# A change to a kernel

A Trainium2 kernel in raw Bass. Each change is traced through the code before it is run; then its result is given, and at the end why.

## The inputs

From the reference program:

~~~python
D_MODEL = 2048
BATCH = 1
SEQ = 512
DEPTH = 1
CHUNK = 64
EPS = 1e-6
SSM_WIDTH = D_MODEL // 4
SSM_GROUP = 16
SSM_GROUPS = SSM_WIDTH // SSM_GROUP
SSM_STATE = 64
MLSTM_WIDTH = D_MODEL - SSM_WIDTH
MLSTM_HEADS = 4
MLSTM_HEAD_DIM = MLSTM_WIDTH // MLSTM_HEADS
CONV_WIDTH = 4
PEER_HEADS = 8
PEER_QUERY_DIM = 256
PEER_NKEYS = 128
PEER_TOPK = 16
PEER_EXPERTS = PEER_NKEYS * PEER_NKEYS
PEER_TOKEN_BLOCK = 128
IN_SPLITS = (SSM_WIDTH, MLSTM_WIDTH, MLSTM_WIDTH, MLSTM_HEADS, MLSTM_HEADS, D_MODEL, D_MODEL)
IN_WIDTH = sum(IN_SPLITS)
IN_OFFSETS = tuple(int(o) for o in np.cumsum(IN_SPLITS)[:-1])
kernel_name = 'hybrid_s5_mlstm_peer_block'
~~~

The reference program's inputs, by name, type and shape:

~~~text
x: float32 [1, 512, 2048]
norm1_g: float32 [1, 2048]
w_in: float32 [1, 2048, 7688]
lam_re: float32 [1, 32, 64]
lam_im: float32 [1, 32, 64]
log_dt: float32 [1, 32]
b_re: float32 [1, 32, 64, 16]
b_im: float32 [1, 32, 64, 16]
c_re: float32 [1, 32, 16, 64]
c_im: float32 [1, 32, 16, 64]
d_skip: float32 [1, 512]
w_glu: float32 [1, 512, 4096]
conv_w: float32 [1, 4, 1536]
conv_b: float32 [1, 1536]
w_q: float32 [1, 4, 384, 384]
w_k: float32 [1, 4, 384, 384]
w_v: float32 [1, 4, 384, 384]
b_i: float32 [1, 4]
b_f: float32 [1, 4]
mh_gain: float32 [1, 1536]
mlstm_skip: float32 [1, 1536]
w_mlstm_out: float32 [1, 1536, 2048]
w_out: float32 [1, 2048, 2048]
norm2_g: float32 [1, 2048]
w_query: float32 [1, 2048, 2048]
key1: float32 [1, 8, 128, 128]
key2: float32 [1, 8, 128, 128]
expert_u: float32 [1, 16384, 2048]
expert_v: float32 [1, 16384, 2048]
norm_f_g: float32 [2048]
~~~

## The kernel

This version passes the check below. Parts that the changes do not touch are left out, as marked.

~~~python
from contextlib import ExitStack
import numpy as np
import concourse.bass as bass
from concourse import mybir
ALU = mybir.AluOpType
ACT = mybir.ActivationFunctionType
AX_X = mybir.AxisListType.X
F32 = mybir.dt.float32
F32R = mybir.dt.float32r
I32 = mybir.dt.int32
U32 = mybir.dt.uint32
P = 128
T = 512
D = 2048
KC = D // P
SSM_W, ML_W, HEADS, HD = 512, 1536, 4, 384
SC, MC, HC = SSM_W // P, ML_W // P, HD // P
TB = T // P
STATE, GROUP, GROUPS = 64, 16, 32
PH, NKEY, TOPK = 8, 128, 16
EPS = 1e-6
UNIT = 2048
U_SSM, U_XM, U_Z, U_GA, U_GB = 0, 4, 16, 28, 44
U_GLU, U_QKV, U_YB, U_WO = 60, 68, 76, 92
U_HEAD = 108
U_FILL = U_HEAD + 6 * PH
U_HOT = U_FILL + 4
GROUPS_E = 32
TD = T - P
BLOCKS = TD // 32
N_UP = 4 * GROUPS_E
N_FILL, N_HOT = 4 * PH, 4 * PH + 4
N_PLAIN = N_HOT + 4 * BLOCKS
U_PLAIN = U_HOT + 4 * BLOCKS
U_DOWN = U_FILL + N_UP - N_FILL
EARLY = GROUPS_E
U_PAIR = U_DOWN + 4 * (EARLY - 1)
N_STREAM = U_PAIR + 8 * (GROUPS_E - EARLY) + 4
GROUPS_D = GROUPS_E // 2
SLOTS = PH * TOPK
FIN_V = 11
TE = TD - P
G1 = 9
G2 = GROUPS_D - G1
J1 = 8 * G1
FIRST_COPIES = N_PLAIN // 4
BATCH1 = 32
def _counts(total, *parts):
    starts, at = [], 0
    for size, times in parts:
        for _ in range(times):
            starts.append((at, min(size, total - at)))
            at += starts[-1][1]
    assert at == total, at
    return starts
SLOTS1 = _counts(SLOTS, (3, N_UP - N_PLAIN - 8 + 4), (2, 4))
# ... lines 57 to 63 stand in the diff
    return 16 * sum(size for _, size in ALL_BATCHES[b % 2:b + 1:2])
def _batch_of(batches, s):
    return next(b for b, (s0, size) in enumerate(batches) if s0 <= s < s0 + size)
O_GLU, O_QKV, O_YB, O_WO, O_UP = 60, 92, 132, 148, 164
V_G1, V_G2, V_GF, V_DSKIP, V_CW, V_CB, V_GAIN, V_SKIP = 0, 16, 32, 48, 52, 100, 112, 124
V_LRE, V_LIM, V_LDT, V_BI, V_BF, N_VEC = 136, 152, 168, 184, 185, 186
LOG2E, LN2_HI, LN2_LO = 1.4426950408889634, 0.693359375, -2.12194440e-4
ROUND = 12582912.0
HALF_PI = (1.5703125, 4.837512969970703125e-4, 7.54978995489188216e-8)
NEG_BIG = -3.0e38
S5_STEPS, ML_STEPS, PK_STEPS, PICK_STEPS = 99, 14, 73, 70
def build(nc, a, out_d):
    ctx = ExitStack()
    with ctx:
        base = (nc.sbuf_base + 63) // 64 * 64
        room = nc.sbuf_usable_end - base
        def S(name, shape, dt, kb):
            size = 4 * int(np.prod(shape[1:]))
            assert kb * 1024 + size <= room, (name, kb * 1024 + size, room)
            return nc.alloc_sbuf_tensor_at(name, shape, dt, offset=base + int(kb * 1024))
        def sem(name):
            return ctx.enter_context(nc.semaphore(name))
        raw = S("raw", [P, 2, UNIT], F32, 0)
        whi = S("whi", [P, 2, UNIT], F32R, 16)
        wlo = S("wlo", [P, 2, UNIT], F32R, 32)
        vec = S("vec", [P, N_VEC], F32, 202)
        ones = S("ones", [P, P], F32, 202.75)
        ones_r = S("ones_r", [P, P], F32R, 203.25)
        ident = S("ident", [P, P], F32, 203.75)
        tri = S("tri", [P, P], F32, 204.25)
        iota = S("iota", [P, P], F32, 204.75)
        rs = S("rs", [P, T], F32, 205.25)
        sq = S("sq", [P, 2, T], F32, 176)
        ms = S("ms", [P, T], F32, 180)
        nt = S("nt", [P, T], F32, 182)
        xt = S("xt", [P, 2, T], F32, 184)
        sqf = S("sqf", [P, 2, T], F32, 192)
        sq_sum = S("sq_sum", [P, T], F32, 200)
        hn_hi = S("hn_hi", [P, KC, T], F32R, 48)
        hn_lo = S("hn_lo", [P, KC, T], F32R, 80)
        x = S("x", [P, KC, T], F32, 112)
        uT = S("uT", [P, SC, T], F32, 144)
        stage = S("stage", [P, 2, T], F32, 152)
        cp = S("cp", [P, 2, 16, 32], F32, 156)
        craw = S("craw", [P, 2, 16, 32], F32, 160)
        wif = S("wif", [P, KC, 64], F32, 164)
        ust = S("ust", [P, SC, 2, T], F32R, 184)
        sk = S("sk", [P, 4, T], F32R, 144)
        b_raw = S("b_raw", [P, 4, 2, P], F32, 164)
        bk = S("bk", [P, 4, 2, P], F32R, 164)
        b_hi = S("b_hi", [P, 4, 2, P], F32R, 140)
        cc = S("cc", [P, 2, 4, 32], F32, 169)
        pc = S("pc", [P, 2, 9, 4], F32, 170)
        rc = S("rc", [P, 8], F32, 170.5)
        cw = S("cw", [P, 40, 16], F32, 171)
        stab = S("stab", [P, 2, 16, 32], F32, 160)
        ptab = S("ptab", [P, 2, 9, 16], F32, 174)
        gt = S("gt", [P, 4, T], F32, 184)
        gout = S("gout", [P, 3, T], F32, 192)
        tab = S("tab", [P, 2, 2, T], F32, 112)
        bus = S("bus", [P, 2, T], F32, 120)
        rin = S("rin", [P, 2, T], F32, 124)
        wst = S("wst", [P, 2, T], F32, 128)
        rout = S("rout", [P, 2, T], F32, 132)
        dtmp = S("dtmp", [P, 2, T], F32, 136)
        ptmp = S("ptmp", [P, 2, T], F32, 140)
        uc = S("uc", [P, T], F32, 198)
        xcs = S("xcs", [P, 2, 2, T], F32R, 120)
        xms = S("xms", [P, 2, 2, T], F32R, 132)
        cv = S("cv", [P, 2, T], F32, 128)
        y_hi = S("y_hi", [P, SC, T], F32R, 176)
        y_lo = S("y_lo", [P, SC, T], F32R, 184)
        sgt = S("sgt", [P, 2, T], F32, 112)
        vt = S("vt", [P, 2, T], F32, 116)
        sa = S("sa", [P, 2, T], F32, 132)
        xc_hi = S("xc_hi", [P, MC, T], F32R, 48)
        xc_lo = S("xc_lo", [P, MC, T], F32R, 72)
        q_hi = S("q_hi", [P, HC, T], F32R, 96)
        q_lo = S("q_lo", [P, HC, T], F32R, 102)
        k_hi = S("k_hi", [P, HC, T], F32R, 108)
# ... lines 144 to 206 left out
        idx_f = S("idx_f", [P, 4, SLOTS], F32, 88)
        tok = S("tok", [P, 1], F32, 90)
        idx_v = S("idx_v", [P, 4, SLOTS], U32, 92)
        idx_e = S("idx_e", [P, SLOTS], U32, 94)
        gate3 = S("gate3", [P, SLOTS], F32, 94.5)
        el = S("el", [P, SLOTS], F32, 95)
        ac = S("ac", [P, SLOTS], F32, 95.5)
# ... lines 214 to 219 left out
        idx_v1 = S("idx_v1", [P, SLOTS], U32, 90.5)
        idx_e1 = S("idx_e1", [P, SLOTS], U32, 91)
        gate1 = S("gate1", [P, SLOTS], F32, 91.5)
        el1 = S("el1", [P, SLOTS], F32, 88)
        ac1 = S("ac1", [P, SLOTS], F32, 88.5)
# ... lines 225 to 314 left out
        def _(sp):
# ... lines 316 to 346 left out
            for g in range(GROUPS_D - 1):
                for v in range(8):
# ... lines 349 to 354 left out
                    if v % 2 == 1 and g + 2 < GROUPS_D:
                        sp.wait_ge(gated_done, 8 * g + 8 + v)
                        nb = (BLOCKS if g + 2 >= G1 else TE // 32) // 4
# ... lines 358 to 361 left out
                    nt_ = TD if g + 1 >= G1 else TE
# ... lines 363 to 376 left out
        def _(pool):
# ... lines 378 to 535 left out
                pool.tensor_tensor(wlo[:, nk, :], raw[:, nk, :], whi[:, nk, :].bitcast(F32), ALU.subtract)\
                    .then_inc(lo_done, 1)
            pool.wait_ge(proj_free, O_UP)
            pool.dma_start(h2_d, h2[:]).then_inc(h2_copied, 16)
            pool.wait_ge(khi_done, 1)
            pool.wait_ge(lo_done, U_HEAD + 4)
            pool.tensor_tensor(key_lo, key_raw[:], key_hi.bitcast(F32), ALU.subtract).then_inc(klo_done, 1)
            def indices(hd):
                for r in range(2):
                    pool.wait_ge(eq_done, 2 * hd + r + 1)
                    for tb in range(TB):
                        e = eqs[r][:, tb * TOPK:(tb + 1) * TOPK, :]
                        last = pool.tensor_tensor(
                            e, e, i12[:, r, tb, :].unsqueeze(1).to_broadcast([P, TOPK, TOPK]), ALU.mult)
                    last.then_inc(eqm_done, 1)
            def head_lo(hd, units):
                for n in units:
                    next_lo(U_HEAD // 2 + 3 * hd + n // 2, n % 2)
            head_lo(0, range(3, 6))
            with pool.Fori(1, PH) as hd:
                head_lo(hd, (0, 1))
                indices(hd - 1)
                head_lo(hd, (2, 3, 4, 5))
            next_lo(U_FILL // 2, 0)
            indices(PH - 1)
            for jj in (1, 2, 3):
                next_lo((U_FILL + jj) // 2, jj % 2)
            ups_flat = up_d.rearrange("n p (t o) -> (n p t) o", o=1)
            ups1_flat = up1_d[0:J1].rearrange("n p (t o) -> (n p t) o", o=1)
            gg_src = g_d.rearrange("n i (g j) t -> g i n (j t)", j=8)
            def activation1(s):
                if s >= SLOTS:
                    return
                b = _batch_of(BATCHES1, s)
                if b >= 2 and s == BATCHES1[b][0]:
                    pool.wait_ge(ac_done, b - 1)
                pool.indirect_dma_start(el1[:, s:s + 1], None, ups1_flat,
                                        bass.IndirectOffsetOnAxis(ap=idx_e1[:, s:s + 1], axis=0))\
                    .then_inc(el_in[b % 2], 16)
            def rows1(s):
                if s >= 4:
                    pool.wait_ge(acc_done, s - 3)
                pool.indirect_dma_start(gv1[s % 4][:], None, ev_d,
                                        bass.IndirectOffsetOnAxis(ap=idx_v1[:, s:s + 1], axis=0),
                                        bounds_check=J1 * P - 1, oob_is_err=False).then_inc(gv_in[s % 4], 16)
            pool.wait_ge(small_done, 2)
            for k in range(2):
                pool.wait_ge(up_out[k], _up_count(J1 // 2))
            for s in range(2 * BATCH1):
                activation1(s)
            pool.wait_ge(hot_used, 8 + 16 * BLOCKS)
            for b in range(2):
                pool.wait_ge(gst_out[b], 16 * (BLOCKS // 2))
            pool.wait_ge(ev_out, 16 * N_UP)
            for s in range(4):
                rows1(s)
            pool.dma_start(gg[:, 0, 0:TE // 32, :], gg_src[0][:, 0:TE // 32, :]).then_inc(g_in, 16)
            for s in range(4, SLOTS):
                rows1(s)
                activation1(s - 4 + 2 * BATCH1)
            pool.wait_ge(acc_done, SLOTS)
            def load_residual(q):
                pool.dma_start(h2[:, 4 * q:4 * q + 4, :], h2_d[:, 4 * q:4 * q + 4, :]).then_inc(h2_copied, 16)
            pool.wait_ge(proj_done, O_UP + N_UP)
            def activation(s):
                if s >= SLOTS:
                    return
                b = _batch_of(SLOTS2, s)
                if s == SLOTS2[b][0]:
                    pool.wait_ge(ac_done, NB1 + b - 1)
                pool.indirect_dma_start(el[:, s:s + 1], None, ups_flat,
                                        bass.IndirectOffsetOnAxis(ap=idx_e[:, s:s + 1], axis=0))\
                    .then_inc(el_in[(NB1 + b) % 2], 16)
            def rows(s):
                if s >= 3:
                    pool.wait_ge(acc_done, SLOTS + s - 2)
                pool.indirect_dma_start(gv[s % 3][:], None, ev_d,
                                        bass.IndirectOffsetOnAxis(ap=idx_v[:, 0, s:s + 1], axis=0))\
                    .then_inc(gv_in[s % 3], 16)
            for s in range(3):
                rows(s)
            for k in range(2):
                pool.wait_ge(up_out[k], _up_count(N_UP // 2))
            lead = SLOTS2[1][0] + SLOTS2[1][1]
            for s in range(lead):
                activation(s)
            for s in range(3, SLOTS):
                rows(s)
                activation(s - 3 + lead)
                if s >= 12 and s % 8 == 4 and s < 44:
                    load_residual((s - 12) // 8)
            pool.wait_ge(gated_done, N_UP)
            pool.memset(sq_sum[:], 0.0).then_inc(qsum_done, 1)
            for d in range(KC - 4):
                add_square(1, d, sqf, d % 2)
            pool.wait_ge(small_done, 3)
            for d in range(FIN_V, KC):
                pool.wait_ge(hg_done, d - FIN_V + 1)
                pool.tensor_tensor(fin[:, d, :], hg[:, d - FIN_V, :], rs[:], ALU.mult).then_inc(finp_done, 1)
        @block.scalar
        def _(act):
            def met():
                act.wait_ge(const_done, 4)
            def split_hi(m, k, free=None):
                act.wait_ge(raw_in[k], 16 * m + 16)
                if free is not None:
                    act.wait_ge(*free)
                act.activation(whi[:, k, :], raw[:, k, :], ACT.Copy).then_inc(hi_done, 1)
            def next_hi(m, k, free):
                nm, nk = (m, 1) if k == 0 else (m + 1, 0)
                split_hi(nm, nk, free)
            def root(r):
                act.wait_ge(ms_done, r + 1)
                act.activation(rs[:], ms[:], ACT.Abs_reciprocal_sqrt).then_inc(rt_done, 1)
            act.wait_ge(const_done, 4)
            act.activation(ones_r[:], ones[:], ACT.Copy).then_inc(const_done, 1)
            g1 = vec[:, V_G1:V_G1 + KC]
            act.wait_ge(vec_in, 16)
            for d in range(KC):
                p = d // 2
                if d % 4 == 0:
                    act.wait_ge(x_in[d // 4], 16)
                act.activation(hn_hi[:, d, :], x[:, d, :], ACT.Copy, scale=g1[:, d:d + 1]).then_inc(ahi_done, 1)
                if p >= 2 and d % 2 == 0:
                    act.wait_ge(ssq_done, 2 * p - 2)
                act.activation((sq, sqf)[p % 2][:, d % 2, :], x[:, d, :], ACT.Square).then_inc(sq_done, 1)
                if d == 3:
                    split_hi(0, 0)
            split_hi(0, 1)
            root(0)
            split_hi(1, 0, (proj_done, 1))
            split_hi(1, 1, (proj_done, 2))
            split_hi(2, 0, (proj_done, 3))
            for d in range(KC):
                act.wait_ge(xn_done, d + 1)
                if d < KC - 1:
                    act.wait_ge(u3_done, d + 1)
                else:
                    act.wait_ge(proj_done, SC)
                act.activation(hn_hi[:, d, :], x[:, d, :], ACT.Copy).then_inc(ahi_done, 1)
            act.wait_ge(proj_free, SC)
            def spilled(m, k, func):
                next_hi(m, k, (proj_done, 2 * m + k))
                act.wait_ge(proj_done, 2 * m + k + 1)
                act.wait_ge(stage_out[k], 16 * (m - U_Z // 2))
                act.activation(stage[:, k, :], mm[k][:], func).then_inc(proj_free, 1)
                act.wait_ge(proj_free, 2 * m + k + 1)
                act.dma_start(spill[2 * m + k - U_Z], stage[:, k, :]).then_inc(stage_out[k], 16)
            def conv_high(n, k):
                act.wait_ge(cv_done, n + 1)
                act.activation(cv[:, k, :], cv[:, k, :], ACT.Silu).then_inc(silu_done, 1)
                met()
                act.wait_ge(silu_done, n + 1)
                act.wait_ge(xc_out[k], 16 * (n // 2))
                act.activation(xcs[:, k, 0, :], cv[:, k, :], ACT.Copy).then_inc(xchi_done, 1)
            def mlstm_tile(m, k, first=False):
                n = 2 * (m - U_XM // 2) + k
                next_hi(m, k, (proj_done, 2 * m + k))
                if not first:
                    conv_high(n - 1, 1 - k)
                act.wait_ge(proj_done, 2 * m + k + 1)
                act.wait_ge(xm_out[k], 16 * (m - U_XM // 2))
                act.activation(stage[:, k, :], mm[k][:], ACT.Copy).then_inc(xmhi_done, 1)
                act.activation(xms[:, k, 0, :], mm[k][:], ACT.Copy).then_inc(proj_free, 1)
            mlstm_tile(U_XM // 2, 0, first=True)
            mlstm_tile(U_XM // 2, 1)
            with act.Fori(U_XM // 2 + 1, U_Z // 2) as m:
# ... lines 703 to 768 left out
            def head(h):
# ... lines 770 to 774 left out
                def weights(s):
                    act.wait_ge(en_done, 4 * h + s + 1)
                    act.activation(ex[:, s % 2, 0:T - P * s], ex[:, s % 2, 0:T - P * s], ACT.Exp).then_inc(ex_done, 1)
# ... lines 778 to 782 left out
                weights(0)
                qkv(5)
                weights(1)
# ... lines 786 to 790 left out
                weights(2)
# ... lines 792 to 795 left out
                weights(3)
# ... lines 797 to 897 left out
            def ups(hd, first=False):
                m = U_HEAD // 2 + 3 * hd
                for jj in range(4):
                    if jj or not first:
# ... lines 902 to 909 left out
            ups(0, first=True)
# ... lines 911 to 955 left out
            def down_hi(g, v):
                if g < G1 or (g == G1 and v == 0):
                    if 8 * g + v:
                        act.wait_ge(half_done, 8 * g + v)
                elif v % 2 == 1:
                    act.wait_ge(half_done, 8 * G1 + 4 * (g - G1) + v // 2 + 1)
                else:
                    act.wait_ge(v_done, 16 * (g - G1) + 2 * v)
                split_hi((U_DOWN + v + 1) // 2 + 4 * g, (v + 1) % 2)
            act.wait_ge(proj_done, O_UP + N_UP)
            for g in range(GROUPS_D - 1):
                for v in range(8):
                    down_hi(g, v)
                    met()
                    act_high(g % 2, v, 8 * g + 8 + v, g + 1 >= G1)
# ... lines 971 to 994 left out
        def _(dve):
# ... lines 996 to 1136 left out
            for i in range(1, 9):
                c0, s0 = ptab[:, 0, i - 1, :], ptab[:, 1, i - 1, :]
                tt(e1, c0, c0, ALU.mult)
                tt(e2, s0, s0, ALU.mult)
                tt(ptab[:, 0, i, :], e1, e2, ALU.subtract)
                stt(ptab[:, 1, i, :], c0, 2.0, s0, ALU.mult, ALU.mult)
# ... lines 1143 to 1594 left out
            step(dve.scalar_tensor_tensor(idx_e[:], idx_f[:, 0, :], float(T), tok[:].to_broadcast([P, SLOTS]),
# ... lines 1596 to 1625 left out
                    dve.tensor_tensor(part, part, bank_parts[b][:, :, 1, :].rearrange("p t j -> p j t"), ALU.add)\
                        .then_inc(gps_free, 1)
            dve.sem_inc(gps_free, 4)
            dve.wait_ge(glo_done, 1)
            dve.wait_ge(lo_done, U_HOT + 1)
            hot_rows(0, 0)
            gate_1, i_1, j_1 = (slot[:, v, TB - 2, :, :].rearrange("p h k -> p (h k)") for v in range(3))
            step(dve.tensor_scalar(tok1[:], tok[:], -float(TD), None, ALU.add))
            step(dve.tensor_scalar(idx_f[:, 3, :], j_1, float(J1 - 1), None, ALU.min))
            step(dve.scalar_tensor_tensor(idx_f[:, 0, :], idx_f[:, 3, :], float(NKEY), i_1, ALU.mult, ALU.add))
            step(dve.scalar_tensor_tensor(idx_e1[:], idx_f[:, 0, :], float(P), tok1[:].to_broadcast([P, SLOTS]),
                                          ALU.mult, ALU.add))
            row_index(idx_v1[:], i_1, j_1)
            step(dve.tensor_tensor(idx_f[:, 0, :], j_1, idx_f[:, 3, :], ALU.is_equal))
            dve.tensor_tensor(gate1[:], idx_f[:, 0, :], gate_1, ALU.mult).then_inc(small_done, 1)
            with dve.Fori(0, BLOCKS // 2 - 1) as r:
                for i in range(8):
                    m = U_HOT // 2 + 4 * r + i // 2
                    next_lo(m, i % 2)
                    hot_rows(8 * r + i + 1, (i + 1) % 2)
                    gather(8 * r + i, i // 4, i % 4)
            for i in range(8):
                r = BLOCKS // 2 - 1
                next_lo(U_HOT // 2 + 4 * r + i // 2, i % 2)
                if i < 7:
                    hot_rows(8 * r + i + 1, (i + 1) % 2)
                gather(8 * r + i, i // 4, i % 4)
            def gate(par, v, n, wide):
                nb = BLOCKS if wide else TE // 32
                g3 = gl[:, v % 2, 0:32 * nb].rearrange("p (n t) -> p n t", n=nb)
                dve.tensor_tensor(g3, g3, gg[:, par, 0:nb, :].rearrange("p n (j t) -> p n j t", j=8)[:, :, v, :],
                                  ALU.mult).then_inc(gated_done, 1)
            def act_low(par, v, n, wide):
                dst, width = (actb, TD) if wide else (acts, TE)
                dve.wait_ge(acthi_done, n + 1)
                dve.tensor_tensor(dst[:, par, 1, v, :], gl[:, v % 2, 0:width], dst[:, par, 0, v, :].bitcast(F32),
                                  ALU.subtract).then_inc(actlo_done, 1)
            def down_lo(g, v):
                split_lo((U_DOWN + v + 1) // 2 + 4 * g, (v + 1) % 2)
            def add_down(g, q):
                for b in range(4):
                    dve.wait_ge(v_done, 16 * (g - G1) + 4 * q + b + 1)
                    dve.tensor_tensor(h2[:, 4 * q + b, 0:TD], h2[:, 4 * q + b, 0:TD], vo2[q % 2][b][:, 0:TD],
                                      ALU.add).then_inc(v_free, 1)
            def add_first(q):
                dve.wait_ge(half_done, 8 * (G1 - 1) + 2 * q + 2)
                for b in range(4):
                    ins = dve.tensor_tensor(h2[:, 4 * q + b, 0:TE], h2[:, 4 * q + b, 0:TE], halves1[4 * q + b], ALU.add)
                    if b % 2 == 1:
                        ins.then_inc(v_free, 1)
            def weigh(s, early):
                buf, sum_, col_, base, nbuf = (gv1, acc1, ac1, 0, 4) if early else (gv, acc, ac, SLOTS, 3)
                dve.wait_ge(gv_in[s % nbuf], 16 * ((0 if early else SLOTS // 4) + s // nbuf + 1))
                if s == 0:
                    dve.tensor_scalar(sum_[:], buf[0][:], col_[:, 0:1], None, ALU.mult).then_inc(acc_done, 1)
                else:
                    dve.wait_ge(acc_done, base + s)
                    dve.scalar_tensor_tensor(sum_[:], buf[s % nbuf][:], col_[:, s:s + 1], sum_[:], ALU.mult, ALU.add)\
                        .then_inc(acc_done, 1)
            def weights1(b):
                s0, size = BATCHES1[b]
                dve.wait_ge(el_in[b % 2], _el_count(b))
                dve.tensor_tensor(ac1[:, s0:s0 + size], el1[:, s0:s0 + size], gate1[:, s0:s0 + size], ALU.mult)\
                    .then_inc(ac_done, 1)
                dve.wait_ge(ac_done, b + 1)
            def weights(b):
                s0, size = SLOTS2[b]
                dve.wait_ge(el_in[(NB1 + b) % 2], _el_count(NB1 + b))
                dve.tensor_tensor(ac[:, s0:s0 + size], el[:, s0:s0 + size], gate3[:, s0:s0 + size], ALU.mult)\
                    .then_inc(ac_done, 1)
                dve.wait_ge(ac_done, len(BATCHES1) + b + 1)
            def early_slots(i):
                for s in range(SLOTS1[i][0], SLOTS1[i][0] + SLOTS1[i][1]):
                    for b, (s0, _) in enumerate(BATCHES1):
                        if s == s0:
                            weights1(b)
                    weigh(s, True)
            def add_gathered(n, t0):
                for b in range(4):
                    dve.wait_ge(acct_done, 4 * n + b + 1)
# ... lines 1706 to 1712 stand in the diff
                        dve.wait_ge(gn_in, 16 + 64 * g)
                    dve.wait_ge(up_in[v % 2], 64 + 64 * g + 16 * (v // 2) + 16)
                    gate((g + 1) % 2, v, 8 * g + 8 + v, g + 1 >= G1)
                    act_low(g % 2, v, 8 * g + 8 + v, g + 1 >= G1)
                    if g == G1 and v == 3:
                        add_gathered(0, TE)
                        dve.wait_ge(acct_free, 4)
                    if v % 2 == 1 and g == G1 - 1:
                        if v == 1:
                            dve.wait_ge(h2_copied, 80)
# ... lines 1723 to 1732 stand in the diff
            for i in range(N_UP - N_PLAIN - 8):
                next_lo(U_PLAIN // 2 + i // 2, i % 2)
                early_slots(i)
            dve.wait_ge(g_in, 16)
            for v in range(8):
                next_lo(U_DOWN // 2 - 4 + v // 2, v % 2)
                dve.wait_ge(up_in[v % 2], 16 * (v // 2) + 16)
                gate(0, v, v, False)
                early_slots(N_UP - N_PLAIN - 8 + v)
                act_low(1, v, v, False)
            for g in range(GROUPS_D - 1):
                down_group(g)
            last, size = SLOTS2[-1]
            for v in range(8):
                if v < 7:
                    down_lo(GROUPS_D - 1, v)
                if v == 0:
                    weights(len(SLOTS2) - 1)
                if v < 2:
                    for s in range(last + size * v // 2, last + size * (v + 1) // 2):
                        weigh(s, False)
                if v == 3:
                    add_gathered(1, TD)
                if v % 2 == 1:
                    add_down(GROUPS_D - 1, v // 2)
            dve.wait_ge(v_free, 8 + 16 * G2)
            norm_scale(2, pv[0])
            dve.sem_inc(small_done, 1)
            step(dve.tensor_scalar(pv[1][:], rs[:], 1.0, None, ALU.mult))
            for d in range(FIN_V):
                dve.scalar_tensor_tensor(fin[:, d, :], h2[:, d, :], vec[:, V_GF + d:V_GF + d + 1], pv[1][:],
                                         ALU.mult, ALU.mult).then_inc(fin_done, 1)
        @block.tensor
        def _(pe):
            def mm3(out, lh, ll, rh, rl, start, stop):
                pe.matmul(out, lh, rh, start=start, stop=False)
                pe.matmul(out, lh, rl, start=False, stop=False)
                return pe.matmul(out, ll, rh, start=False, stop=stop)
            def w(k, c0, width=P):
                return whi[:, k, c0:c0 + width], wlo[:, k, c0:c0 + width]
            def proj(m, k, o, rh, rl, kc=KC, b=None, c0=0, wait=True):
                if wait:
                    pe.wait_ge(lo_done, 2 * m + k + 1)
                pe.wait_ge(proj_free, o - 1)
                out = mm[k if b is None else b][:]
                for d in range(kc):
                    last = mm3(out, *w(k, c0 + P * d), rh[:, d, :], rl[:, d, :], d == 0, d == kc - 1)
                last.then_inc(proj_done, 1)
            def sum_squares(r):
                pe.wait_ge(qsum_done, (KC + 1) * r)
                pe.matmul(st[:], ones[:], sq_sum[:], start=True, stop=True).then_inc(ssq_done, 1)
            pe.wait_ge(const_done, 4)
            for g in range(4):
                for p in (2 * g, 2 * g + 1):
                    pe.wait_ge(sqa_done, p + 1)
                    pe.matmul(st[:], ones[:], (sq, sqf)[p % 2][:, 0, :], start=(p == 0), stop=(p == KC // 2 - 1))\
                        .then_inc(ssq_done, 2)
                pe.wait_ge(lo_done, 1)
                for d in range(4 * g, 4 * g + 4):
                    pe.wait_ge(alo_done[d % 2], d // 2 + 1)
                    last = mm3(mm[0][:], *w(0, P * d), hn_hi[:, d, :], hn_lo[:, d, :], d == 0, d == KC - 1)
            last.then_inc(proj_done, 1)
            for nu in (1, 2):
                proj(nu // 2, nu % 2, nu, hn_hi, hn_lo)
            pe.wait_ge(lo_done, SC)
            pe.wait_ge(proj_free, SC - 2)
            for d in range(KC):
                last = mm3(mm[1][:], *w(1, P * d), hn_hi[:, d, :], hn_lo[:, d, :], d == 0, d == KC - 1)
                if d < KC - 1:
                    last.then_inc(u3_done, 1)
            last.then_inc(proj_done, 1)
            pe.wait_ge(xn_done, KC)
            pe.wait_ge(wif_in, 16)
            for d in range(KC):
                last = pe.matmul(pv[0][0:64, :], wif[:, d, :], x[:, d, :], start=(d == 0), stop=(d == KC - 1))
            last.then_inc(if_done, 1)
            for k in range(2):
                pe.wait_ge(alo_done[k], KC)
            with pe.Fori(U_XM // 2, U_GA // 2) as m:
                for k in range(2):
# ... lines 1813 to 1872 left out
            def head(h, first):
                ma = U_QKV // 2 + h
                o = O_QKV + 10 * h
                def qk(j):
                    if j < 2:
                        pe.wait_ge(proj_free, o - 2 if first else o + j - 1)
# ... lines 1879 to 1921 left out
                if not first:
# ... lines 1923 to 1931 left out
                if not first:
# ... lines 1933 to 1993 left out
            def query(hd, k, first=False):
                pe.wait_ge(lo_done, U_HEAD + 6 * hd + k + 1)
                if not first:
                    pe.wait_ge(qlo_done, 2 * hd)
                for d in range(KC):
                    if first and k == 0:
# ... lines 2000 to 2003 left out
                    if first and k == 1 and d < KC - 1:
# ... lines 2005 to 2020 left out
            query(0, 0, first=True)
            query(0, 1, first=True)
# ... lines 2023 to 2071 left out
            def down(g, v):
# ... lines 2073 to 2076 left out
                for b in range(4):
                    if h == 0:
                        pe.wait_ge(v_free, 16 * (g - G1) + 4 * q + b + 1)
# ... lines 2080 to 2088 left out
            def first_down(g, v, first=False, final=False):
# ... lines 2090 to 2093 left out
                for b in range(4):
                    if first and h == 0 and b % 2 == 0:
# ... lines 2096 to 2102 left out
            for v in range(8):
                if v == 4:
                    pe.wait_ge(proj_free, O_UP + N_UP)
                first_down(0, v, first=True)
            with pe.Fori(1, G1 - 1) as g:
                for v in range(8):
                    first_down(g, v)
            for v in range(8):
                first_down(G1 - 1, v, final=True)
            def gathered(n, sums):
                pe.wait_ge(acc_done, SLOTS * (n + 1))
# ... lines 2114 to 2119 left out
            for v in range(8):
# ... lines 2121 to 2124 left out
                down(G1, v)
            with pe.Fori(G1 + 1, GROUPS_D - 1) as g:
# ... lines 2127 to 2223 left out
~~~

## The check

Each version is built for the chip and then run in the instruction-level simulator with its race detector on. The run must end, and the outputs must be finite and agree with the reference within bounds. A version can fail by a data race, a semaphore race, a deadlock, NaN or inf, wrong values, a read of memory that it has not written, or a refusal by the build. The simulator fills memory that was never written with NaN and refuses most reads of bytes that still belong to an earlier tile.

## Change 1, to the kernel above

~~~diff
--- before.py
+++ after.py
@@ -57,7 +57,7 @@
 BATCHES1 = _counts(SLOTS, (BATCH1, SLOTS // BATCH1))
 def _up_count(pairs):
     return 16 * pairs + 16 * min(pairs, N_PLAIN // 2)
-SLOTS2 = _counts(SLOTS, (7, G1 - 1), (11, 4), (12, 2), (4, 1))
+SLOTS2 = _counts(SLOTS, (5, 1), (6, 4), (7, 4), (11, 5), (12, 1), (4, 1))
 NB1 = len(BATCHES1)
 ALL_BATCHES = BATCHES1 + SLOTS2
 def _el_count(b):
@@ -1706,7 +1706,8 @@
                     dve.tensor_tensor(h2[:, 4 * b:4 * b + 4, t0:t0 + P], h2[:, 4 * b:4 * b + 4, t0:t0 + P],
                                       vo2[0][b][:].rearrange("p (d t) -> p d t", t=P), ALU.add).then_inc(acct_free, 1)
             def down_group(g):
-                s0, size = SLOTS2[g - 1] if g else (0, 0)
+                s0, size = SLOTS2[g]
+                first = 3 if g == 0 else 0
                 for v in range(8):
                     down_lo(g, v)
                     if v == 0:
@@ -1723,10 +1724,12 @@
                         add_first(v // 2)
                     if v % 2 == 1 and g >= G1:
                         add_down(g, v // 2)
-                    if v == 0 and size:
-                        weights(g - 1)
-                    for s in range(s0 + size * v // 8, s0 + size * (v + 1) // 8):
-                        weigh(s, False)
+                    if v == first:
+                        weights(g)
+                    if v >= first:
+                        k, n_ = v - first, 8 - first
+                        for s in range(s0 + size * k // n_, s0 + size * (k + 1) // n_):
+                            weigh(s, False)
             dve.tensor_scalar(zero_r[:], ident[:], 0.0, None, ALU.mult)
             for b in range(2):
                 dve.wait_ge(gst_out[b], 16 * (BLOCKS // 2))
~~~

### Trace

1. The hunks in diff order.
 - `SLOTS2` changes from parts (7, 8), (11, 4), (12, 2), (4, 1) to (5, 1), (6, 4), (7, 4), (11, 5), (12, 1), (4, 1). It feeds `_el_count`, `weights`, the tail of the vector queue, and on the Pool queue `activation` and `lead`. Semaphores touched: `el_in`, `ac_done`, and through the order of issue `gv_in` and `acc_done`.
 - `down_group` takes `SLOTS2[g]` instead of `SLOTS2[g - 1]`, and gains `first = 3 if g == 0 else 0`.
 - The end of the `v` body calls `weights(g)` at `v == first` and spreads the `weigh` calls over `8 - first` values of v. Buffers: `el`, `ac`, `gv`, `acc`.

2. Does the new table cover 128 slots with the right number of batches?
 - 5 + 24 + 28 + 55 + 12 + 4 = 128, so the assert in `_counts` holds.
 - There are 1 + 4 + 4 + 5 + 1 + 1 = 16 batches. `down_group` runs for g = 0..14 and uses batches 0..14. The tail calls `weights(len(SLOTS2) - 1)`, batch 15.
 - Starts: batch 0 at 0; 1..4 at 5, 11, 17, 23; 5..8 at 29, 36, 43, 50; 9..13 at 57, 68, 79, 90, 101; 14 at 112; 15 at 124. Indexing closes.

3. Does the spread inside a group reach each slot once?
 - g = 0: size 5, `n_` = 5, v = 3..7 gives k = 0..4, one slot per v.
 - g = 5: size 7 over 8 values of v covers 29..35, with nothing at v = 0.
 - g = 14: 112 + 12k//8 runs from 112 to 124.
 - The tail takes slots 124, 125 at v = 0 and 126, 127 at v = 1. `weights` comes before the first `weigh` of each batch. Closed.

4. Parities and counts on `el_in`.
 - `NB1` is 128/32 = 4, so `SLOTS2` batch b uses `el_in[b % 2]` in both `activation` and `weights`.
 - Batch 0 waits for `_el_count(4)` = 16·(32 + 32 + 5) = 1104, all from even batches.
 - Refill guard: at the first slot of batch b the Pool waits for `ac_done` >= 4 + b - 1, which means batches up to b - 2 were consumed. Increments of two batches on one semaphore therefore do not mix. Batch 0 needs 3, batch 2 needs 5. No semaphore race appears here.

5. Can group 0 now stall at v = 3?
 - `weights(0)` needs `activation(0..4)`. On the Pool queue these follow `pool.wait_ge(acc_done, SLOTS)`, `pool.wait_ge(proj_done, O_UP + N_UP)`, `rows(0..2)` and the waits `up_out[k]`.
 - The 128 early `weigh` calls end in the `v` loop before `down_group(0)`, so `acc_done` is 128 by then. The up projections precede `first_down` on the tensor queue; it waits at v = 4 for `proj_free` to reach `O_UP + N_UP`.
 - The writes behind `up_out` and the places of `acc` and `gv` are among the left-out lines, so whether `acc` may be written one group earlier cannot be settled here. No printed line opposes it.

6. The third consumer of the table is `lead = SLOTS2[1][0] + SLOTS2[1][1]`.
 - Previously it was 7 + 7 = 14. Now it is 5 + 6 = 11.
 - The Pool issues `activation(0..10)`, then for s = 3..127 `rows(s)` followed by `activation(s - 3 + lead)`, now `activation(s + 8)`.
 - `rows(s)` first runs `pool.wait_ge(acc_done, SLOTS + s - 2)`. `acc_done` is 128 after the early part and 129 + j after late `weigh(j)`, so `rows(s)` needs `weigh(s - 3)`.
 - Question: can a batch be so long that its last activation sits behind a `rows` that needs a `weigh` of the same batch?

7. First trips. s = 3: `rows(3)` needs `acc_done` >= 129, that is `weigh(0)`. That needs batch 0, slots 0..4, all issued in the lead. Then `activation(11)` opens batch 2 and waits for `ac_done` >= 5, given by `weights(0)`. Batch 1 (5..10) is also inside the lead. No cycle.

8. General form. The last slot of batch c is S + n - 1, where S is its start and n its size. It is issued at s = S + n - 9, after a wait for `weigh(S + n - 12)`. `weights(c)` runs after `weigh(S - 1)` and before `weigh(S)`. Progress needs S + n - 12 <= S - 1, that is n <= 11.

9. Middle trip, batch 9 (57..67, n = 11). `activation(67)` is issued at s = 59. `rows(59)` needs `acc_done` >= 185, reached by `weigh(56)`, the last slot of batch 8. `weights(9)` comes later. It closes with no margin.

10. Batch 14 (112..123, n = 12).
 - `activation(123)` is issued at s = 115, behind `rows(115)`, which waits for `acc_done` >= 128 + 113 = 241.
 - 241 is reached only by `weigh(112)`, since 129 + 112 = 241. Before it, after `weigh(111)`, the value is 240.
 - On the vector queue `weigh(112)` follows `weights(14)` in `down_group(14)`: v = 0 calls `weights(14)` and then takes range(112, 113).
 - `weights(14)` waits for `el_in[0]` >= `_el_count(18)`. The even batches sum to 32 + 32 + 5 + 6 + 6 + 7 + 7 + 11 + 11 + 12 = 129 slots, so 2064.
 - At s = 114 the Pool issued `activation(122)`. Even slots issued then number 128, worth 2048. The missing 16 belong to slot 123.
 - So Pool waits for `acc_done` 241, vector waits for `el_in[0]` 2064, and each increment lies behind the other's wait.

11. Could some other increment break the cycle?
 - Every printed `acc_done` increment is the single one in `weigh`. `wait_ge(acc_done, base + s)` and the tensor queue's `SLOTS * (n + 1)` both agree with one per slot.
 - Slots 124..127 belong to odd batch 15 on `el_in[1]`, and are issued after `activation(123)` anyway.
 - The Pool stream itself stops at the `wait_ge`, so the indirect DMA of slot 123 is never issued. Its timing does not matter.

12. Was this cycle absent before? With lead 14, `activation(s + 11)` followed `rows(s)`, and the bound was n <= 14. The former batch 12 (100..111) had its last activation at s = 100, needing `weigh(97)`. Sizes of 12 were therefore fine; the shorter lead makes the remaining 12 too long.

13. Remaining place: `load_residual` runs at s = 12, 20, 28, 36. The last follows `rows(36)`, which needs `weigh(33)` in group 5. Together with the initial h2 copy this gives `h2_copied` 80 before group 8 needs it. This closes.

14. Weighing. The Pool–vector cycle at slots 115/123 and batch 14 follows from printed lines and holds on every schedule. An earlier clash over the bytes of `acc` in group 0 is only possible, in left-out lines. The forecast is that the run proceeds through group 13, enters group 14, and stops with the Pool engine at `rows(115)` and the vector engine in `weights(14)`.

Verdict before the run: it deadlocks (chance of passing: 3 in 100).

### Result

The version deadlocked.

~~~text
DeadlockException: Deadlock detected!
simulate(): machine quiescent with 7 timeline(s) still parked — deadlock:
  Core 0: DVE waits for PL, PL waits for DVE.
  The program has branches, so an instruction said to be still to come may never run.
  Core 0: DVE is stuck at I-11400 (TensorTensor, kernel.py:1694): el_in0 (Sem229) is 2048 and must be >= 2064. PL I-3455 (DMACopy, kernel.py:606) would add 16, but comes 3 instructions after I-3451, where PL is stuck.
  Core 0: PL is stuck at I-3451 (RegisterMove, just before kernel.py:612): acc_done (Sem232) is 240 and must be >= 241. DVE I-11404 (TensorScalarPtr, kernel.py:1683) would add 1, but comes 2 instructions after I-11400, where DVE is stuck; 15 more instructions would add to it.
  Core 0: SP is stuck at I-1086 (DMACopy, kernel.py:341): lo_done (Sem103) is 366 and must be >= 367. DVE I-11406 (TensorTensor, kernel.py:1015) would add 1, but comes 3 instructions after I-11400, where DVE is stuck; 13 more instructions would add to it.
  Core 0: PE is stuck at I-17520 (RegisterAlu, just before kernel.py:1771): lo_done (Sem103) is 366 and must be >= 367. DVE I-11406 (TensorTensor, kernel.py:1015) would add 1, but comes 3 instructions after I-11400, where DVE is stuck; 13 more instructions would add to it.
  Core 0: ACT is stuck at I-6500 (Activation, kernel.py:945): gated_done (Sem223) is 121 and must be >= 122. DVE I-11408 (TensorTensor, kernel.py:1656) would add 1, but comes 4 instructions after I-11400, where DVE is stuck; 6 more instructions would add to it.
~~~

## Trying a fix

Step 10 found it: DVE in `weights(14)` has `el_in0` 2048 of 2064, PL at `rows(115)` has `acc_done` 240 of 241. A repair can keep every `SLOTS2` batch within `lead`, now 11. Resizing the table does so and leaves the shorter lead and earlier start alone.

~~~diff
--- before.py
+++ after.py
@@ -58,5 +58,5 @@
 def _up_count(pairs):
     return 16 * pairs + 16 * min(pairs, N_PLAIN // 2)
-SLOTS2 = _counts(SLOTS, (5, 1), (6, 4), (7, 4), (11, 5), (12, 1), (4, 1))
+SLOTS2 = _counts(SLOTS, (5, 1), (6, 4), (7, 4), (11, 6), (5, 1))
 NB1 = len(BATCHES1)
 ALL_BATCHES = BATCHES1 + SLOTS2
~~~

The sizes still total 128 in 16 batches, and none exceeds 11. Batch 14 is now 112..122; `activation(122)` follows `rows(114)`, which needs only `weigh(111)`. Batch 15 takes 123..127, its last activation needs `weigh(116)`, and the tail weighs two slots, then three. Both `el_in` totals become 2048. The failed run had reached group 14, so earlier clashes are unlikely; an unseen fault in the tail is the remaining risk. Chance of passing: 93 in 100.

The patched version passed the check.

The run confirms that six batches of 11 and a last one of 5 end without a cycle and with values in bounds; it was not made on a chip. The patch cures the fault and adds no wait. It gives up the 12-slot batch, which becomes 11, and the final batch grows from 4 to 5. The bound has no slot to spare. Another place to mend is `lead` in the Pool queue.

## Why change 1 failed

The last activation of a batch may wait only for a `weigh` that comes before that batch, so no batch that reaches past the initial lead may hold more slots than `lead`. The rule comes from the code. In the original kernel `lead` was 14 and the longest batch 12, which left two slots to spare. A chip would hang too: the hang page of the Trainium skill names an unsatisfiable set of semaphore waits as a cause.

The trace in hindsight. Steps 8 and 10 decided it, and both hold. Step 5 left open, over left-out lines, whether `acc` may be written one group earlier; the patched version keeps that order and passed, which settles it for the simulator only.

To carry over. When a batch table is resized, recompute every value derived from its entries, here the prefetch lead, and check for the longest batch that its last prefetch does not wait on a slot of the same batch.
